# A change to a kernel

A Trainium2 kernel in raw Bass. Each change is traced through the code before it is run; then its result is given, and at the end why.

## The inputs

From the reference program:

~~~python
D_MODEL = 1024
BATCH = 1
SEQ = 1024
DEPTH = 1
DEC_BATCH = 8
DEC_SEQ = 1
PAST_LEN = 4096
PAGE_SIZE = 128
N_META = 16
SSD_HEADS = 8
SSD_HEAD_DIM = 64
SSD_WIDTH = SSD_HEADS * SSD_HEAD_DIM
SSD_GROUPS = 2
D_STATE = 64
CONV_W = 4
CONV_DIM = SSD_WIDTH + 2 * SSD_GROUPS * D_STATE
SSD_CHUNK = 128
MLA_HEADS = 8
QK_NOPE = 64
QK_ROPE = 32
QK_DIM = QK_NOPE + QK_ROPE
V_DIM = 64
MLA_WIDTH = MLA_HEADS * V_DIM
Q_LORA = 384
KV_LORA = 256
ROPE_THETA = 10000.0
Q_BLOCK = 128
ATTN_SCALE = QK_DIM ** -0.5
D_FF = -(-8 * D_MODEL // (3 * 256)) * 256
EPS = 1e-6
IN_COLS = SSD_WIDTH + CONV_DIM + SSD_HEADS + Q_LORA + KV_LORA + QK_ROPE
IN_SPLITS = (SSD_WIDTH, SSD_WIDTH + CONV_DIM, SSD_WIDTH + CONV_DIM + SSD_HEADS,
             SSD_WIDTH + CONV_DIM + SSD_HEADS + Q_LORA, IN_COLS - QK_ROPE)
kernel_name = 'hybrid_ssd_mla_meta_decoder_step'
~~~

The reference program's inputs, by name, type and shape:

~~~text
x_prompt: float32 [1, 1024, 1024]
x_sample: float32 [8, 1, 1024]
cache_kv_latent: float32 [1, 320, 128, 256]
cache_k_rope: float32 [1, 320, 128, 32]
state_conv: float32 [1, 8, 3, 768]
state_ssm: float32 [1, 8, 8, 64, 64]
page_table: int32 [8, 32]
meta_tokens: float32 [16, 1024]
attn_norm_g: float32 [1, 1024]
w_in: float32 [1, 1024, 1960]
conv_w: float32 [1, 4, 768]
conv_b: float32 [1, 768]
dt_bias: float32 [1, 8]
a_log: float32 [1, 8]
d_skip: float32 [1, 8]
ssd_norm_g: float32 [1, 512]
q_norm_g: float32 [1, 384]
w_uq: float32 [1, 384, 768]
kv_norm_g: float32 [1, 256]
w_ukv: float32 [1, 256, 1024]
q_head_g_nope: float32 [1, 64]
q_head_g_rope: float32 [1, 16]
k_head_g_nope: float32 [1, 64]
k_head_g_rope: float32 [1, 16]
mla_out_g: float32 [1, 512]
w_out: float32 [1, 1024, 1024]
ffn_norm_g: float32 [1, 1024]
w_gate: float32 [1, 1024, 2816]
w_up: float32 [1, 1024, 2816]
w_down: float32 [1, 2816, 1024]
~~~

## The kernel

This version passes the check below. Parts that the changes do not touch are left out, as marked.

~~~python
import math
from contextlib import ExitStack
import concourse.bass as bass
from concourse import mybir
F32 = mybir.dt.float32
F32R = mybir.dt.float32r
I32 = mybir.dt.int32
ALU = mybir.AluOpType
ACT = mybir.ActivationFunctionType
AXX = mybir.AxisListType.X
RMAX = bass.bass_isa.ReduceOp.max
ds = bass.ds
P = 128
D = 1024
KD = D // P
META = 16
SEQ = 1024
T = META + SEQ
NS = 8
TOK = T + NS
NT = SEQ // P
ODD = META + NS
SH, SP_, SN, SG = 8, 64, 64, 2
SW = SH * SP_
CONV = SW + 2 * SG * SN
CT = CONV // P
H, NOPE, ROPE, VD = 8, 64, 32, 64
HALF = ROPE // 2
QK = NOPE + ROPE
QL, KL = 384, 256
# ... lines 31 to 45 left out
class Steps:
    def __init__(self, sem, name):
        self.sem, self.name, self.base, self.n, self.loop = sem, name, 0, 0, None
# ... lines 49 to 51 left out
    def end(self, times):
        assert self.n - self.start == self.loop[1], (self.name, self.n - self.start)
# ... lines 54 to 64 left out
def bc(ap, n, axis):
    shape = list(ap.shape)
    shape.insert(axis, n)
    return ap.unsqueeze(axis).to_broadcast(shape)
def by_head(ap, width):
    return ap.rearrange("p (h d) -> p h d", d=width)
def tiles_block(nc, a, s, regions, loads):
    ctx = ExitStack()
    sb = lambda name, shape: ctx.enter_context(nc.sbuf_tensor("t_" + name, shape, F32))
    sems = []
    def sem(name):
        sems.append(nc.alloc_semaphore("t_" + name))
# ... lines 77 to 82 stand in the diff
    qn_g = sb("qn_g", [P, QL // P])
    kvn_g = sb("kvn_g", [P, KL])
    dt_b = sb("dt_b", [P, SH])
    neg_a = sb("neg_a", [P, SH])
    d_skip = sb("d_skip", [P, SH])
    gqk = sb("gqk", [QK, 1])
    gk = sb("gk", [QK, 1])
    cs = sb("cs", [P, NT + 1, 2 * HALF])
    ident = sb("ident", [P, P])
    upper = sb("upper", [P, P])
    ones = sb("ones", [P, P])
    mhalf = sb("mhalf", [P, 2 * H])
# ... lines 95 to 101 stand in the diff
    z = [sb(f"z{i}", [P, SW]) for i in range(2)]
    dq = [sb(f"dq{i}", [P, N_DQ]) for i in range(2)]
    kv = [sb(f"kv{i}", [P, N_KV]) for i in range(2)]
    junk = sb("junk", [P, D])
    junk_cl = sb("junk_cl", [P, QL + KL])
    junk_kr = sb("junk_kr", [P, ROPE])
    junk_y = sb("junk_y", [P, SW])
# ... lines 109 to 114 left out
    zex = sb("zex", [P, SW])
    xs = sb("xs", [P, SW])
# ... lines 117 to 121 left out
    seg = sb("seg", [P, SH, P])
    cbm = sb("cbm", [P, SG, P])
    xdt = sb("xdt", [P, SW])
# ... lines 125 to 149 stand in the diff
    gain_loaded = sem("gain_loaded")
    up_weights = sem("up_weights")
    names = """consts a_exp folded up_folded x_squared x_rstd x_normed xT_ready0 xT_ready1 xT_copied0 xT_copied1
# ... lines 153 to 159 left out
    q_normed k_normed qT_ready0 qT_ready1 kT_ready0 kT_ready1 qT_copied0 qT_copied1 kT_copied0 kT_copied1
    y_done y_squared y_rstd y_normed
    sconv_ready sconv_copied rawn_ready rawn_copied rawl_ready rawl_copied stout_ready stout_copied""".split()
# ... lines 163 to 170 stand in the diff
    def out(ins, name):
        ins.then_inc(S[name], 1)
    def rows(t):
# ... lines 174 to 177 left out
    def free(eng, name, t):
        if not (isinstance(t, int) and t <= 0):
            eng.wait_ge(stored[name], t * 16 + 16)
    block = ctx.enter_context(nc.Block())
    @block.sync
    def _(sp):
# ... lines 184 to 195 left out
        def store(t):
            if isinstance(t, int) and t == 0:
                pieces = [(0, META, 0, True), (META, ODD, T, False)]
# ... lines 199 to 202 left out
            for lo, hi, at, prompt in pieces:
                dst = a["kv_latent_prompt"][0, 0, ds(at, hi - lo), :] if prompt else a["kv_latent_sample"][0, :, 0, :]
                sp.dma_start(dst, lat[lo:hi, :]).then_inc(stored["lat"], 16)
            data("kr_done", t + 1)
            for lo, hi, at, prompt in pieces:
                dst = a["k_rope_prompt"][0, 0, ds(at, hi - lo), :] if prompt else a["k_rope_sample"][0, :, 0, :]
                sp.dma_start(dst, kr[lo:hi, :]).then_inc(stored["kr"], 16)
            data("v_copied", t + 1)
            for lo, hi, at, _ in pieces:
                sp.dma_start(s["v"][ds(at, hi - lo), :], v[lo:hi, :]).then_inc(stored["v"], 16)
            data("qT_copied1", t + 1)
            data("y_normed", t + 1)
            for lo, hi, at, _ in pieces[:1]:
                sp.dma_start(s["ys"][ds(at, hi - lo), :], ys[lo:hi, :]).then_inc(stored["ys"], 16)
            for lo, hi, at, _ in pieces:
                sp.dma_start(s["qT"][:, :, ds(at, hi - lo)].rearrange("h d t -> d h t"),
                             qT[:, :, lo:hi]).then_inc(stored["qT"], 16)
            data("kT_copied1", t + 1)
            for lo, hi, at, _ in pieces:
                sp.dma_start(s["kT"][:, :, ds(at, hi - lo)].rearrange("h d t -> d h t"),
                             kT[:, :, lo:hi]).then_inc(stored["kT"], 16)
# ... lines 224 to 246 left out
        sp.dma_start(s["s_z"], z[0][META:ODD, :]).then_inc(stored["odd"], 16)
        sp.wait_ge(S["xs_copied"], 1)
        sp.dma_start(s["s_x"], xs[META:ODD, :]).then_inc(stored["odd"], 16)
        sp.wait_ge(S["bn_copied"], 1)
        sp.dma_start(s["s_bc"], bn[META:ODD, :]).then_inc(stored["odd"], 16)
        sp.wait_ge(S["dt_done"], 1)
        sp.dma_start(s["s_dt"], dts[META:ODD, DT, :]).then_inc(stored["odd"], 16)
        sp.dma_start(s["s_dta"], dts[META:ODD, DTA, :]).then_inc(stored["odd"], 16)
        sp.wait_ge(S["rawn_copied"], 1)
        sp.dma_start(a["conv_sample"][0, :, 0:2, :], a["state_conv"][0, :, 1:3, :]).then_inc(last_stored, 16)
        sp.dma_start(a["conv_sample"][0, :, 2, :], rawn[META:ODD, :]).then_inc(last_stored, 16)
        sp.wait_ge(S["q_normed"], 1)
        sp.dma_start(s["s_q"], q[META:ODD, :, :]).then_inc(stored["odd"], 16)
        sp.wait_ge(S["k_normed"], 1)
        sp.wait_ge(S["kn_taken"], 1)
        sp.dma_start(s["s_k"], k[META:ODD, :, :]).then_inc(stored["odd"], 16)
# ... lines 263 to 269 left out
        sp.wait_ge(S["kv_ready"], NT + 1)
        for n in ("qT", "kT", "v"):
            sp.wait_ge(stored[n], 16 * (NT + 1))
        for t in range(loads.EARLY):
            loads.load(sp, t)
        store(8)
        sp.wait_ge(S["rawl_copied"], 1)
        sp.dma_start(a["conv_prompt"][0, 0, :, :], rawl[:, :]).then_inc(last_stored, 16)
        sp.wait_ge(S["stout_copied"], 1)
        for b2 in range(2):
            for g in range(SG):
# ... lines 281 to 291 stand in the diff
            pool_steps(pool, pool.tensor_tensor(out=src, in0=src, in1=eps[0:src.shape[0], 0:src.shape[1]], op=ALU.add))
            return pool.tensor_tensor(out=dst, in0=src, in1=mhalf[0:src.shape[0], 0:src.shape[1]], op=ALU.pow)
        def norm_x(t):
# ... lines 295 to 297 left out
        pool_steps(pool, pool.memset(ident[:, :], 0.0))
        pool_steps(pool, pool.affine_select(out=ident[:, :], in_=ident[:, :], compare_op=ALU.not_equal, fill=1.0,
                                            base=0, pattern=[[-1, P]], channel_multiplier=1))
        pool_steps(pool, pool.memset(upper[:, :], 1.0))
        pool.affine_select(out=upper[:, :], in_=upper[:, :], compare_op=ALU.is_ge, fill=0.0, base=0,
# ... lines 303 to 314 left out
        def rope(dst, src, tmp, t, R, heads):
            c, sn = cs_now[0:R, 0:HALF], cs_now[0:R, HALF:2 * HALF]
            if heads:
                c, sn = bc(c, H, 1), bc(sn, H, 1)
                x1, x2, d1, d2 = src[:, :, 0:HALF], src[:, :, HALF:ROPE], dst[:, :, 0:HALF], dst[:, :, HALF:ROPE]
            else:
                x1, x2, d1, d2 = src[:, 0:HALF], src[:, HALF:ROPE], dst[:, 0:HALF], dst[:, HALF:ROPE]
# ... lines 322 to 380 left out
    def _(act):
# ... lines 382 to 502 left out
        act.wait_ge(stored["odd"], 16 * N_ODD_STORES)
# ... lines 504 to 516 left out
    def _(dve):
# ... lines 518 to 539 left out
        def convolve(t, p):
            R = rows(t)
            odd = R == ODD
# ... lines 543 to 565 left out
        def iteration(t, p, ahead, after_it):
            R = rows(t)
            odd = R == ODD
# ... lines 569 to 648 left out
            if not odd:
                dve.wait_ge(stored["ys"], t * 16)
# ... lines 651 to 657 left out
        dve.wait_ge(stored["odd"], 16 * N_ODD_STORES)
# ... lines 659 to 666 left out
    def _(pe):
# ... lines 668 to 803 left out
        pe.wait_ge(S["qT_copied1"], NT + 1)
        turn([ps[0:3, 6 + n // 4, n % 4 * P:(n % 4 + 1) * P] for n in range(CT)],
             [raw[0][:, n, P:P + 3] for n in range(CT)], "rawl_ready")
        pe.wait_ge(S["kT_copied0"], NT + 1)
        turn([ps[:, 5, n * P:(n + 1) * P] for n in range(2)], [state[:, n * P:(n + 1) * P] for n in range(2)], "stout_ready")
    ctx.close()
    nc.clear_and_free_semaphores(sems)
# ... lines 811 to 813 left out
class Regions:
    def __init__(self, nc, ctx):
        self.nc = nc
        self.wide = self.arena(ctx, "wide", 2 * H * T)
        self.n_lo, self.w_lo = self.wide.part(0, H * T), self.wide.part(H * T, H * T)
    def arena(self, ctx, name, size):
        ctx.enter_context(self.nc.sbuf_tensor("r_" + name, [P, size], F32))
        return Arena(self.nc, self.nc.sbuf_base - 4 * size, size)
    def add(self, nc, ctx):
        self.n_hi = self.arena(ctx, "n_hi", KD * (SEQ + NS))
        self.w_hi = self.arena(ctx, "w_hi", KM * D)
        self.rows = self.arena(ctx, "rows", 2 * KD * P)
        sb = lambda name, shape: ctx.enter_context(nc.sbuf_tensor("r_" + name, shape, F32))
        self.mix_g, self.ffn_g, self.mhalf, self.eps = sb("mix_g", [P, KM]), sb("ffn_g", [P, KD]), sb("mhalf", [P, 2]), sb("eps", [P, 2])
        self.ident = self.w_lo.views(KM * D)("ident", [P, P])
class Arena:
    def __init__(self, nc, base, size):
        self.nc, self.base, self.size = nc, base, size
    def part(self, at, size):
        return Arena(self.nc, self.base + 4 * at, size)
    def views(self, at=0):
        def view(name, shape, dt=F32):
            nonlocal at
            begin, at = at, at + (math.prod(shape[1:]) + 7) // 8 * 8
            assert at <= self.size, (name, at, self.size)
            return self.nc.alloc_sbuf_tensor_at(name, shape, dt, offset=self.base + 4 * begin)
        return view
class QkvLoads:
    EARLY = 4
    def __init__(self, nc, ctx, s, regions):
        self.s = s
# ... lines 845 to 851 stand in the diff
        return NT - t
    def load(self, sp, t):
        cols = slice(t * P, min(T, (t + 1) * P))
        n = cols.stop - cols.start
        done = self.loaded[self.load_of[t]]
        sp.dma_start(self.k[:, :, cols], self.s["kT"][:, :, cols].rearrange("h d t -> d h t")).then_inc(done, 16)
        sp.dma_start(self.q[:, :, cols], self.s["qT"][:, :, cols].rearrange("h d t -> d h t")).then_inc(done, 16)
        sp.dma_start(self.v[0:n, self.slot(t), :], self.s["v"][cols, :]).then_inc(done, 16)
class OutWeights:
    def __init__(self, nc, ctx, regions):
        sem = lambda name: ctx.enter_context(nc.semaphore("w_" + name))
        self.raw = regions.w_lo.views()("w_raw", [P, KM, D])
        self.hi, self.lo = regions.w_hi.views()("w_hi", [P, KM, D], F32R), regions.w_lo.views()("w_lo", [P, KM, D], F32R)
        rows = regions.rows.views()
        self.ys = [rows(f"m_ys{i}", [P, SW]) for i in range(2)]
        self.at = [rows(f"m_at{i}", [P, H * VD]) for i in range(2)]
        self.lo_by_pool, self.lo_by_dve = (0, 1, 2, 4, 6), (3, 5, 7)
        self.loaded, self.hi_done, self.gains_loaded = sem("loaded"), sem("hi_done"), sem("gains_loaded")
        self.lo_done = [sem(f"lo_done{i}") for i in range(2)]
        self.rows_loaded = [sem(f"rows_loaded{i}") for i in range(2)]
    def load_rows(self, sp, s, i, t):
        R, row, att_row = (NS, T, SEQ) if t == 0 else (P, (t - 1) * P + META, (t - 1) * P)
        sp.dma_start(self.ys[i % 2][0:R, :], s["ys"][row:row + R, :]).then_inc(self.rows_loaded[i % 2], 16)
# ... lines 875 to 877 left out
    def low(self, eng, k):
        eng.wait_ge(self.hi_done, k + 1)
        eng.tensor_tensor(out=self.lo[:, k, :], in0=self.raw[:, k, :], in1=self.hi[:, k, :].bitcast(F32),
                          op=ALU.subtract).then_inc(self.lo_done[k in self.lo_by_dve], 1)
# ... lines 882 to 884 left out
class Pages:
    def __init__(self, nc, ctx, a, s, regions):
        sb = lambda name, shape, dt=F32: ctx.enter_context(nc.sbuf_tensor("p_" + name, shape, dt))
        sem = lambda name: ctx.enter_context(nc.semaphore("p_" + name))
        self.a, self.s = a, s
        self.ids = sb("ids", [1, NS * NPG], I32)
        self.latn = [region.views()(f"p_latn{i}", [P, NPG, KL]) for i, region in enumerate((regions.w_hi, regions.n_hi))]
        self.krn = [sb(f"krn{i}", [P, NPG, ROPE]) for i in range(2)]
        self.wk = sb("wk", [P, 2, H * NOPE])
        self.ident = sb("ident", [P, P])
        self.qn = sb("qn", [NOPE, H, NS])
        self.qr = sb("qr", [P, H, NS])
        self.ids_loaded, self.w_loaded = sem("ids_loaded"), sem("w_loaded")
        self.lat_loaded = [[sem(f"lat_loaded{i}{g}") for g in range(NG)] for i in range(2)]
    def load_ids_and_weights(self, sp):
# ... lines 900 to 903 left out
        sp.dma_start(self.qn[:, :, :], self.s["qT"][:, 0:NOPE, T:TOK].rearrange("h d b -> d h b")).then_inc(self.w_loaded, 16)
        for j in range(GP):
            sp.dma_start(self.qr[j * ROPE:(j + 1) * ROPE, :, :],
                         self.s["qT"][:, NOPE:QK, T:TOK].rearrange("h d b -> d h b")).then_inc(self.w_loaded, 16)
        sp.wait_ge(self.ids_loaded, 16)
    def load(self, sp, b, p):
        for pg in range(NPG):
            with sp.register(f"page{b}_{pg}") as reg:
                sp.reg_load(reg, self.ids[0:1, ds(b * NPG + pg, 1)])
                page = sp.snap(reg, min_val=0, max_val=self.a["cache_kv_latent"].shape[1] - 1)
                for dst, src in ((self.latn, "cache_kv_latent"), (self.krn, "cache_k_rope")):
                    sp.dma_start(dst[p][:, pg, :],
                                 self.a[src][0, ds(page, 1), :, :].rearrange("o t d -> (o t) d")).then_inc(
                                     self.lat_loaded[p][pg // GP], 16)
# ... lines 918 to 924 stand in the diff
    for t in range(NT):
        nh = {0: 8, 1: 4, 2: 2, 3: 2}.get(t, 1)
        units += [(t, list(range(h, h + nh))) for h in range(0, H, nh)]
    for u, at in enumerate((39, 43)):
        units.insert(at, (NT, list(range(u * HT, (u + 1) * HT))))
    K = len(units)
    first_unit = [min(n for n in range(K) if units[n][0] == t) for t in range(NT)]
    last_unit = [max(n for n in range(K) if units[n][0] == t) for t in range(NT)]
    tails = [n for n in range(K) if units[n][0] == NT]
    assert all(n % 2 == 1 for n in tails)
    jobs = []
    for t in range(NT):
# ... lines 937 to 942 left out
    ps = ctx.enter_context(nc.psum_tensor("a_ps", [P, 8, 512], F32))
    flat = ps[:, :, :].rearrange("p b c -> p (b c)")
    q, k, v = qkv.q, qkv.k, qkv.v
    prob = [sb(f"prob{i}", [P, T]) for i in range(2)]
# ... lines 947 to 952 left out
    lsum = [sb(f"lsum{t}", [P, H]) for t in range(NT)]
    ltail = sb("ltail", [P, H // HT])
    att = sb("att", [P, NT, H * VD])
# ... lines 956 to 958 left out
    ident = pages.ident
    loaded, load_of, loads = qkv.loaded, qkv.load_of, qkv.counts
    consts, scores_ready, max_ready, exp_done = [
        sem(n) for n in ("consts", "scores_ready", "max_ready", "exp_done")]
# ... lines 963 to 968 left out
    block = ctx.enter_context(nc.Block())
# ... lines 970 to 992 left out
    def is_tail(n):
        return units[n][0] == NT
# ... lines 995 to 1003 stand in the diff
            sp.wait_ge(att_done, outputs(last_unit[t]))
            sp.dma_start(s["att"][t * P + lo - META:(t + 1) * P - META, :], att[lo:P, t, :]).then_inc(att_stored, 16)
        for u in range(H // HT):
            sp.wait_ge(att_done, outputs(tails[u]))
            for j in range(HT):
                h = u * HT + j
                sp.dma_start(s["att"][SEQ - META:SEQ, h * VD:(h + 1) * VD],
                             atail[j * QT + QT - META:(j + 1) * QT, u, :]).then_inc(att_stored, 16)
        sp.wait_ge(att_stored, 16 * (NT + H))
    @block.gpsimd
    def _(pool):
        pool_steps(pool, pool.memset(ident[:, :], 0.0))
        pool_steps(pool, pool.affine_select(out=ident[:, :], in_=ident[:, :], compare_op=ALU.not_equal, fill=1.0,
                                            base=0, pattern=[[-1, P]], channel_multiplier=1))
        pool_steps(pool, pool.memset(mask[:, :], 0.0))
        pool_steps(pool, pool.affine_select(out=mask[:, :], in_=mask[:, :], compare_op=ALU.is_ge, fill=NEG,
                                            base=0, pattern=[[-1, P]], channel_multiplier=1))
        pool_steps(pool, pool.memset(tmask[:, :], 0.0))
        for j in range(HT):
            own = slice(j * QT, (j + 1) * QT)
            ins = pool.affine_select(out=tmask[own, :], in_=tmask[own, :], compare_op=ALU.is_ge, fill=NEG,
                                     base=META - QT, pattern=[[-1, META]], channel_multiplier=1)
        ins.then_inc(consts, 1)
    @block.vector
    def _(dve):
# ... lines 1029 to 1055 left out
        def finish(j):
# ... lines 1057 to 1061 left out
            dve.tensor_tensor(out=by_head(att[:, t, cols], VD), in0=by_head(ps[:, BACK_BANK, 0:len(heads) * VD], VD),
                              in1=bc(l, VD, 2), op=ALU.mult).then_inc(att_done, 1)
# ... lines 1064 to 1082 left out
    def _(act):
        def exps(n):
# ... lines 1085 to 1095 left out
            ins.then_inc(exp_done, 1)
# ... lines 1097 to 1115 left out
    def _(pe):
        def scores(n):
            if n >= 2:
                pe.wait_ge(exp_done, n - 1)
            if not is_tail(n):
                t, heads = units[n]
                at, W = places(n)
                if n == first_unit[t]:
                    pe.wait_ge(loaded[load_of[t]], loads[load_of[t]])
# ... lines 1125 to 1129 left out
            else:
                u = tails.index(n)
                lo = 1536 * (n % 2)
                pe.wait_ge(loaded[load_of[NT]], loads[load_of[NT]])
# ... lines 1134 to 1142 left out
        def turn(n):
            pe.wait_ge(exp_done, n + 1)
# ... lines 1145 to 1179 left out
        def back(j):
# ... lines 1181 to 1183 left out
            for w in range(len(heads_of(j)) // 2):
                ins = pe.transpose(ps[:, BACK_BANK, w * P:(w + 1) * P], oT[j % 4][:, w, :], ident[:, :])
            ins.then_inc(back_ready, 1)
        def tail_values(n):
            u = tails.index(n)
            pe.wait_ge(oT_copied, sum(job[-1] < n for job in jobs))
            def weigh(b, w, src):
                for i in range(HT):
                    h = u * HT + i
                    ins = pe.matmul(ps[i * QT:(i + 1) * QT, O_BANK, 0:VD], src[0:w, i * QT:(i + 1) * QT],
                                    v[0:w, qkv.slot(b), h * VD:(h + 1) * VD], start=(b == 0), stop=(b == NT))
                return ins
            pe.wait_ge(copied[0], first_turns(n))
            pe.transpose(ps[0:META, 6, 0:P], prob[n % 2][:, SEQ:T], ident[:, :]).then_inc(turned[0], 1)
# ... lines 1198 to 1203 left out
            weigh(NT, META, ptl).then_inc(o_ready, 1)
        pe.wait_ge(consts, 2)
        for n in range(K + BACK):
# ... lines 1207 to 1211 left out
                scores(n)
            if n - 2 in ending:
                values(ending[n - 2])
# ... lines 1215 to 1226 stand in the diff
        self.rs, self.krs = tail("s_b_rs", [P, NPG, H]), tail("s_b_krs", [P, NPG])
        self.scs = [tail(f"s_b_scs{i}", [P, P]) for i in range(2)]
        self.mxp, self.mx8, self.mxd = tail("s_b_mxp", [P, H]), tail("s_b_mx8", [H, 1]), tail("s_b_mxd", [H, H])
        self.lp, self.ol, self.oLT = tail("s_b_lp", [P, H]), tail("s_b_ol", [P, KL]), tail("s_b_oLT", [P, 2, H, NS])
        self.m_all, self.l_all = tail("s_b_m_all", [1, NS * H]), tail("s_b_l_all", [1, NS * H])
        self.ones8, self.ones, self.sel = tail("s_b_ones8", [H, P]), tail("s_b_ones", [P, 1]), tail("s_b_sel", [P, H])
        self.wv = tail("s_b_wv", [P, 2, H * VD])
        self.q1, self.k1 = tail("s_b_q1", [NS, H, QK]), tail("s_b_k1", [NS, H, QK])
        self.gq, self.gk = tail("s_b_gq", [NS, QK]), tail("s_b_gk", [NS, QK])
        self.v1, self.oup = tail("s_b_v1", [NS, H * VD]), tail("s_b_oup", [NS, H * VD])
# ... lines 1237 to 1242 stand in the diff
    merge_in merge_exp att_done
    dec_done xd_done u_done h1_done hc_done sy_done y_gated y_squared y_rstd y_normed m_saved""".split()
        self.S = {n: sem(n) for n in names}
        self.pool_steps, self.dve_steps = Steps(sem("pool_steps"), "samples pool"), Steps(sem("dve_steps"), "samples dve")
    def out(self, ins, name):
        ins.then_inc(self.S[name], 1)
# ... lines 1249 to 1252 left out
    def load_new(self, sp):
# ... lines 1254 to 1259 left out
        sp.dma_start(self.v1[:, :], s["v"][T:TOK, :]).then_inc(self.new_loaded, 16)
# ... lines 1261 to 1270 left out
    def store(self, sp):
        sp.wait_ge(self.S["att_done"], 1)
        sp.dma_start(self.s["att"][SEQ:SEQ + NS, :], self.oup[:, :]).then_inc(self.stored, 16)
# ... lines 1274 to 1297 left out
        S, ps, ssq, sraw, rs, steps = self.S, self.ps, self.ssq[p], self.sraw[p], self.rs, self.dve_steps
# ... lines 1299 to 1337 left out
    def merge(self, dve):
        S, steps, row = self.S, self.dve_steps, lambda i: self.mg[:, i, :]
# ... lines 1340 to 1350 left out
        dve.wait_ge(S["up_ready"], 1)
# ... lines 1352 to 1380 left out
    def up(self, pe):
# ... lines 1382 to 1387 left out
        self.out(ins, "up_ready")
def samples_block(nc, a, s, pages, regions, weights, d):
    ctx = ExitStack()
    sb = lambda name, shape, dt=F32: ctx.enter_context(nc.sbuf_tensor("s_b_" + name, shape, dt))
    sem = lambda name: ctx.enter_context(nc.semaphore("s_" + name))
    HP = d.HP
    BH = NS * SH
    ps = d.ps
    latn, krn, lat_loaded, w_loaded, ids_loaded = pages.latn, pages.krn, pages.lat_loaded, pages.w_loaded, pages.ids_loaded
    wk, qn, qr = pages.wk, pages.qn, pages.qr
    latT = [sb(f"latT{i}", [P, 2, GP, P]) for i in range(2)]
    krT = [sb(f"krT{i}", [GP * ROPE, P]) for i in range(2)]
# ... lines 1400 to 1407 left out
    krsq = sb("krsq", [P, NPG, ROPE])
    krs = sb("krs", [P, NPG])
    ssq, rs, sraw, prob, scs = d.ssq, d.rs, d.sraw, d.prob, d.scs
    ident, mhalf, eps = regions.ident, regions.mhalf, regions.eps
    at_state = regions.w_lo.views()
    h0, u0 = at_state("s_b_h0", [BH, SP_, SN]), at_state("s_b_u0", [BH, SP_, SN])
    xb, Bs, Cs = sb("xb", [BH, SP_]), sb("Bs", [BH, SN]), sb("Cs", [BH, SN])
    xd = sb("xd", [BH, SP_])
    sy = sb("sy", [BH, SP_])
# ... lines 1417 to 1423 stand in the diff
    out = d.out
    def after(eng, name, n):
# ... lines 1426 to 1428 left out
    def _(sp):
        ukv = a["w_ukv"][0].rearrange("(c p) (h x) -> p c h x", p=P, x=NOPE + VD)
        sp.dma_start(h0[:, :, :], a["state_ssm"][0].rearrange("b h p n -> (b h) p n")).then_inc(ssd_loaded, 16)
        sp.dma_start(xb[:, :], s["s_x"].rearrange("b (h p) -> (b h) p", p=SP_)).then_inc(ssd_loaded, 16)
        for r in range(4):
            for dst, lo in ((Bs, 0), (Cs, P)):
                sp.dma_start(dst[r:BH:4, :], s["s_bc"][:, lo:lo + P].rearrange("b (g n) -> b g n", n=SN)).then_inc(ssd_loaded, 16)
        sp.dma_start(dt1[:, :], s["s_dt"].rearrange("b h -> (b h)").unsqueeze(1)).then_inc(ssd_loaded, 16)
        sp.dma_start(dta[:, :], s["s_dta"].rearrange("b h -> (b h)").unsqueeze(1)).then_inc(ssd_loaded, 16)
        for b in range(NS):
            sp.dma_start(dsk[b * SH:(b + 1) * SH, :], a["d_skip"].rearrange("o h -> h o")).then_inc(ssd_loaded, 16)
        sp.dma_start(zn[:, :], s["s_z"]).then_inc(ssd_loaded, 16)
        d.load_new(sp)
        for m in range(1, NS // 2):
            for p in range(2):
# ... lines 1444 to 1446 left out
                pages.load(sp, b, p)
                if b == 2:
                    sp.wait_ge(S["sy_done"], 1)
                    sp.wait_ge(y_stored, 16)
                    for k in range(KM):
                        sp.dma_start(weights.raw[:, k, :], a["w_out"][0, k * P:(k + 1) * P, :]).then_inc(weights.loaded, 16)
                if b == 3:
# ... lines 1454 to 1460 left out
                    sp.dma_start(regions.ffn_g[:, :], a["ffn_norm_g"][0].rearrange("(k p) -> p k", p=P)).then_inc(weights.gains_loaded, 16)
        sp.wait_ge(S["y_normed"], 1)
        sp.dma_start(s["ys"][T:TOK, :], yn[:, :]).then_inc(d.stored, 16)
        sp.wait_ge(d.stored, 16)
# ... lines 1465 to 1467 left out
    def _(act):
# ... lines 1469 to 1481 left out
        def slot(b, p, g, ahead, behind):
# ... lines 1483 to 1501 left out
            if b == NS - 1 and g in (5, 6):
                if g == 5:
                    act.wait_ge(weights.loaded, 16 * KM)
# ... lines 1505 to 1512 left out
        for g in range(NG):
            slot(0, 0, g, True, False)
            if g == 1:
                act.wait_ge(ssd_loaded, 16 * N_SSD)
# ... lines 1517 to 1531 left out
    def _(pool):
# ... lines 1533 to 1557 left out
        pool.affine_select(out=ident[:, :], in_=ident[:, :], compare_op=ALU.not_equal, fill=1.0,
                           base=0, pattern=[[-1, P]], channel_multiplier=1)
        pool_steps(pool, pool.memset(d.sel[:, :], 0.0))
        for j in range(4):
            pool_steps(pool, pool.affine_select(out=d.sel[:, :], in_=d.sel[:, :], compare_op=ALU.not_equal, fill=1.0,
                                                base=-HP * j, pattern=[[-1, H]], channel_multiplier=1))
# ... lines 1564 to 1569 left out
        for g in range(NG):
            slot(0, 0, g, True, False)
            if g == 1:
                pool.wait_ge(ssd_loaded, 16 * N_SSD)
# ... lines 1574 to 1584 left out
        pool.dma_start(a["ssm_sample"][0].rearrange("b h p n -> (b h) p n"), h0[:, :, :]).then_inc(y_stored, 16)
# ... lines 1586 to 1590 left out
        pool.wait_ge(y_stored, 16)
        pool.dma_start(s["s_y"].rearrange("b (h p) -> (b h) p", p=SP_), sy[:, :]).then_inc(y_stored, 16)
        for g in range(NG):
            slot(NS - 1, 1, g, g + 1 < NG, True)
            if g == 0:
                pool.wait_ge(y_stored, 32)
                pool.dma_start(yn[:, :], s["s_y"]).then_inc(y_loaded, 16)
# ... lines 1598 to 1602 left out
    def _(dve):
# ... lines 1604 to 1670 left out
        for g in range(NG):
# ... lines 1672 to 1674 left out
            if g == 2:
                dve.wait_ge(y_loaded, 16)
# ... lines 1677 to 1765 left out
class UpWeights:
    def __init__(self, nc, ctx, regions):
        sem = lambda name: ctx.enter_context(nc.semaphore("u_" + name))
        self.halves = regions.arena(ctx, "halves", 4 * KM * P)
        at_first, at_second = self.halves.views(), regions.w_hi.views()
        self.raw = regions.rows.views()("gu_raw", [P, 2, KD, P])
        self.hi, self.lo = [], []
        for i, view in enumerate((at_first, at_second)):
            self.hi.append(view(f"f_gu_hi{i}", [P, 2, KD, P], F32R))
            self.lo.append(view(f"f_gu_lo{i}", [P, 2, KD, P], F32R))
        self.loaded, self.hi_done, self.lo_done = sem("loaded"), sem("hi_done"), sem("lo_done")
    def load(self, sp, a, col):
        for j, w in enumerate(("w_gate", "w_up")):
            sp.dma_start(self.raw[:, j, :, :], a[w][0, :, ds(col, P)].rearrange("(k p) c -> p k c", p=P)).then_inc(self.loaded, 16)
    def high(self, act, f, p, j):
        act.activation(self.hi[p][:, j, :, :], self.raw[:, j, :, :], ACT.Copy).then_inc(self.hi_done, 1)
    def low(self, pool, f, p, j):
        pool.wait_ge(self.hi_done, f * 2 + j + 1)
        pool.tensor_tensor(out=self.lo[p][:, j, :, :], in0=self.raw[:, j, :, :], in1=self.hi[p][:, j, :, :].bitcast(F32),
                           op=ALU.subtract).then_inc(self.lo_done, 1)
def mixing_block(nc, a, s, h, nT_hi, nT_lo, up, regions, weights, d):
    ctx = ExitStack()
    sb = lambda name, shape, dt=F32: ctx.enter_context(nc.sbuf_tensor("m_" + name, shape, dt))
    sem = lambda name: ctx.enter_context(nc.semaphore("m_" + name))
    ps = d.ps
    AW = H * VD
    LAST = NT
    mix_g, ffn_g, mhalf, eps, ident = regions.mix_g, regions.ffn_g, regions.mhalf, regions.eps, regions.ident
    ys, at = weights.ys, weights.at
# ... lines 1795 to 1806 left out
    S = {x: sem(x) for x in names}
    pool_steps, dve_steps = Steps(sem("pool_steps"), "mixing pool"), Steps(sem("dve_steps"), "mixing dve")
    block = ctx.enter_context(nc.Block())
    def out(ins, name):
        ins.then_inc(S[name], 1)
# ... lines 1812 to 1821 left out
    def _(sp):
        sp.dma_start(h[:, 1, :], a["x_prompt"][0, 0:P, :]).then_inc(x_loaded[0], 16)
        sp.dma_start(h[:, 2:NT + 1, :], a["x_prompt"][0, P:SEQ, :].rearrange("(t p) d -> p t d", p=P)).then_inc(x_loaded[1], 16)
        sp.dma_start(h[0:NS, 0, :], a["x_sample"].rearrange("b s d -> (b s) d")).then_inc(x_loaded[1], 16)
        for i in range(2, NT + 1):
# ... lines 1827 to 1830 left out
            if i == LAST:
                sp.wait_ge(d.stored, 32)
            sp.wait_ge(S["atT_ready"], i - 1)
            weights.load_rows(sp, s, i, tile(i))
        sp.wait_ge(S["atT_ready"], NT + 1)
# ... lines 1836 to 1865 left out
    def _(act):
# ... lines 1867 to 1884 left out
        for i in range(NT + 1):
# ... lines 1886 to 1896 left out
            if i == LAST:
                act.wait_ge(up.loaded, 32)
# ... lines 1899 to 1906 left out
    def _(dve):
# ... lines 1908 to 1918 left out
        def residual(i):
# ... lines 1920 to 1923 left out
            rows_ = h[0:R, tile(i), :].rearrange("p (c n) -> p c n", c=2)
# ... lines 1925 to 1968 left out
        dve.wait_ge(d.stored, 32)
# ... lines 1970 to 1982 left out
    def _(pe):
# ... lines 1984 to 2044 left out
        for i in range(NT + 1):
            project(i)
    ctx.close()
def ffn_block(nc, a, ps, h, nT_hi, nT_lo, up, regions):
    ctx = ExitStack()
    sb = lambda name, shape, dt=F32: ctx.enter_context(nc.sbuf_tensor("f_" + name, shape, dt))
    sem = lambda name: ctx.enter_context(nc.semaphore("f_" + name))
    KF = FF // P
    PARTS = KF // 2
    COLS = SEQ + NS
    NC = 3
    W = COLS // NC
    TILES = NT + 1
    start = sb("start", [P, 2])
    down_parts, hid_parts = regions.w_hi.views(4 * KD * P), regions.w_lo.views()
    gu_hi, gu_lo, gu_loaded = up.hi, up.lo, up.loaded
# ... lines 2061 to 2067 left out
    n_s, nv_s = at_last("f_n_s", [NS, D]), at_last("f_nv_s", [P, KD, NS])
    st_s = sb("st_s", [NS, 2])
    hid_s = [sb(f"hid_s{i}", [P, 2, CG]) for i in range(2)]
# ... lines 2071 to 2077 stand in the diff
    block = ctx.enter_context(nc.Block())
    def out(ins, name):
        ins.then_inc(S[name], 1)
# ... lines 2081 to 2092 left out
    def _(sp):
# ... lines 2094 to 2098 left out
        def load_down(i):
            row = i * 2 * P if known(i) else sp.snap(i * 2 * P)
            if not (known(i) and i == 0):
                sp.wait_ge(S["wd_lo_done"], i)
# ... lines 2103 to 2110 left out
        for t in range(TILES):
            if t == 0:
                sp.wait_ge(S["sample_done"], 1)
                sp.dma_start(a["y_sample"][:, 0, :], h[0:NS, 0, :]).then_inc(y_stored, 16)
            else:
                sp.wait_ge(S["h_added"], (PARTS - 1) * TILES + t + 3)
                sp.dma_start(a["y_prompt"][0, (t - 1) * P:t * P, :], h[:, t, :]).then_inc(y_stored, 16)
        sp.wait_ge(y_stored, 16 * TILES)
    @block.gpsimd
    def _(pool):
# ... lines 2121 to 2123 left out
        def part(i, q):
            for fi in range(2):
# ... lines 2126 to 2128 left out
                if fi == 1:
                    pool.wait_ge(S["wd_hi_done"], i + 1)
                    out(pool.tensor_tensor(out=wd_lo[:, :, :], in0=wd_raw[:, :, :], in1=wd_hi[:, :, :].bitcast(F32),
                                           op=ALU.subtract), "wd_lo_done")
                for c in range(NC):
                    cols = slice(c * W, (c + 1) * W)
                    pool.wait_ge(S["hid_hi_done"], f * NC + c + 1)
# ... lines 2136 to 2140 left out
        pool.wait_ge(S["s_squared"], 1)
        pool_steps(pool, pool.tensor_tensor(out=st_s[:, 0:1], in0=st_s[:, 0:1], in1=regions.eps[0:NS, 0:1], op=ALU.add))
        out(pool.tensor_tensor(out=st_s[:, 1:2], in0=st_s[:, 0:1], in1=regions.mhalf[0:NS, 0:1], op=ALU.pow), "s_rstd")
# ... lines 2144 to 2146 left out
        for j in range(4):
            pool_steps(pool, pool.affine_select(out=sum_s[:, j % 2, :], in_=sum_s[:, j % 2, :], compare_op=ALU.not_equal,
                                                fill=1.0, base=-CG * j, pattern=[[-1, NS]], channel_multiplier=1))
# ... lines 2150 to 2154 left out
    def _(act):
        def high_up(f, p):
            act.wait_ge(gu_loaded, (f + 1) * 32)
            if not (known(f) and f < 2):
                act.wait_ge(S["up_ready"], (f - 1) * NC)
            for j in range(2):
                up.high(act, f, p, j)
        def part(i, q):
            for fi in range(2):
# ... lines 2164 to 2166 left out
                for c in range(NC):
                    cols = slice(c * W, (c + 1) * W)
                    act.wait_ge(S["gate_ready"], f * NC + c + 1)
                    if not (known(f) and f == 0):
                        act.wait_ge(S["hid_lo_done"], f * NC + c - 2)
                        if c == NC - 1:
                            act.wait_ge(S["hid_s_done"], f)
                    out(act.activation(e[c][:, :], ps[:, 2 * ((fi + c) % 2), 0:W], ACT.Exp, scale=-1.0), "exp_done")
                    if fi == 1 and c == 0:
                        act.wait_ge(wd_loaded, (i + 1) * 16)
                        if not (known(i) and i == 0):
                            act.wait_ge(S["down_ready"], i * TILES)
                        out(act.activation(wd_hi[:, :, :], wd_raw[:, :, :], ACT.Copy), "wd_hi_done")
# ... lines 2180 to 2186 stand in the diff
        part(PARTS - 1, 0)
    @block.vector
    def _(dve):
        def add_down(i, q):
            for t in range(TILES):
# ... lines 2192 to 2198 left out
                if known(i) and i == PARTS - 1 and t == 3:
                    dve.wait_ge(S["sample_ready"], 1)
                    rows_ = h[0:NS, 0, :].rearrange("p (c n) -> p c n", c=2)
                    out(dve.tensor_tensor(out=rows_, in0=ps[0:NS, 0:2, :], in1=rows_, op=ALU.add), "sample_done")
                rows_ = h[0:R, t, :].rearrange("p (c n) -> p c n", c=2)
                bank = 4 + 2 * ((q + t) % 2)
                out(dve.tensor_tensor(out=rows_, in0=ps[0:R, bank:bank + 2, :], in1=rows_, op=ALU.add), "h_added")
        def part(i, q):
            for fi in range(2):
# ... lines 2208 to 2210 left out
                for c in range(NC):
                    bank = 2 * ((fi + c) % 2)
                    dve.wait_ge(S["exp_done"], f * NC + c + 1)
# ... lines 2214 to 2216 left out
                    dve.wait_ge(S["up_ready"], f * NC + c + 1)
                    out(dve.tensor_tensor(out=e[c][:, :], in0=ps[:, bank + 1, 0:W], in1=e[c][:, :], op=ALU.mult), "v_ready")
                    if c == NC - 1:
                        dve.wait_ge(S["consts"], 1)
# ... lines 2221 to 2236 stand in the diff
    def _(pe):
        def hidden(f, fi):
            for c in range(NC):
                cols = slice(c * W, (c + 1) * W)
                bank = 2 * ((fi + c) % 2)
# ... lines 2242 to 2253 stand in the diff
                    for k in range(KD):
                        for w, x in ((gu_hi, nT_hi), (gu_hi, nT_lo), (gu_lo, nT_hi)):
                            ins = pe.matmul(ps[:, bank + j, 0:W], w[fi][:, j, k, :], x[:, k, cols],
                                            start=(k == 0 and w is gu_hi and x is nT_hi), stop=(k == KD - 1 and w is gu_lo))
                    out(ins, name)
        def down(i, q):
# ... lines 2260 to 2268 left out
            pe.wait_ge(S["wd_lo_done"], i + 1)
            pe.wait_ge(S["hid_lo_done"], (i + 1) * 2 * NC)
# ... lines 2271 to 2293 left out
def program(nc, a):
    d = lambda name, shape: nc.dram_tensor(name, shape, F32, kind="Internal").ap()
    s = {
        "ys": d("s_ys", (TOK, SW)), "v": d("s_v", (TOK, SW)), "qT": d("s_qT", (H, QK, TOK)), "kT": d("s_kT", (H, QK, TOK)),
        "s_z": d("s_z", (NS, SW)), "s_x": d("s_x", (NS, SW)), "s_bc": d("s_bc", (NS, 2 * P)),
        "att": d("s_att", (SEQ + NS, H * VD)), "s_dt": d("s_dt", (NS, SH)), "s_dta": d("s_dta", (NS, SH)), "s_y": d("s_y", (NS, SW)), "s_q": d("s_q", (NS, H, QK)), "s_k": d("s_k", (NS, H, QK)),
    }
    with nc.allow_non_contiguous_dma(reason="small vectors into columns"):
        with ExitStack() as kept, ExitStack() as both:
            regions = Regions(nc, kept)
            qkv = QkvLoads(nc, kept, s, regions)
            tiles_block(nc, a, s, regions, qkv)
            regions.add(nc, kept)
# ... lines 2307 to 2315 stand in the diff
            nT_hi, nT_lo = (region.views()(name, [P, KD, SEQ + NS], F32R)
                            for name, region in (("nT_hi", regions.n_hi), ("nT_lo", regions.n_lo)))
            mixing_block(nc, a, s, h, nT_hi, nT_lo, up, regions, weights, d)
            both.close()
            ffn_block(nc, a, ps, h, nT_hi, nT_lo, up, regions)
    return s
_OUTS = [
    ("y_prompt", (1, SEQ, D)), ("y_sample", (NS, 1, D)), ("kv_latent_prompt", (1, 1, T, KL)),
    ("k_rope_prompt", (1, 1, T, ROPE)), ("conv_prompt", (1, 1, 3, CONV)), ("ssm_prompt", (1, 1, SH, SP_, SN)),
    ("kv_latent_sample", (1, NS, 1, KL)), ("k_rope_sample", (1, NS, 1, ROPE)), ("conv_sample", (1, NS, 3, CONV)),
    ("ssm_sample", (1, NS, SH, SP_, SN)),
]
def rope_table(np):
    pos = np.zeros((P, NT + 1), np.float32)
    pos[0:META, 0] = np.arange(META)
    pos[META:ODD, 0] = NPG * PAGE
    pos[:, 1:] = META + np.arange(SEQ).reshape(NT, P).T
    inv = np.float32(10000.0) ** (-np.arange(HALF, dtype=np.float32) * np.float32(2.0 / ROPE))
# ... lines 2334 to 2350 left out
~~~

## The check

Each version is built for the chip and then run in the instruction-level simulator with its race detector on. The run must end, and the outputs must be finite and agree with the reference within bounds. A version can fail by a data race, a semaphore race, a deadlock, NaN or inf, wrong values, a read of memory that it has not written, or a refusal by the build. The simulator fills memory that was never written with NaN and refuses most reads of bytes that still belong to an earlier tile. The race detector takes semaphore waits and drains, with what follows from them, as order. Queue order serves between TensorE's matmuls and transposes, except in the row-tile case below; on another engine it does not order a compute instruction's write after an earlier compute instruction's read, whatever the distance. It also counts as data races, when nothing orders them, two engines on one PSUM bank and 32-partition quadrant, reads included; two matmuls from different row tiles of one tiling mode into one bank and quadrant; and two Pool instructions in which different Q7 cores both read or both write the same 16 partitions, the cores being counted from each operand's start partition. A wait on an engine's compute instruction covers its earlier compute instructions. Most reads of SBUF or PSUM bytes last written under another tensor's name are refused, padding included.

## Change 1, to the kernel above

~~~diff
--- before.py
+++ after.py
@@ -77,6 +77,10 @@
         return sems[-1]
     ps = ctx.enter_context(nc.psum_tensor("t_ps", [P, 8, 512], F32))
     w_in = regions.wide.views()("t_w_in", [P, KD, IN])
+    stout, rawl = sb("stout", [P, 2, P]), sb("rawl", [3, CONV])
+    ys, lat, kr, v = sb("ys", [P, SW]), sb("lat", [P, KL]), sb("kr", [P, ROPE]), sb("v", [P, SW])
+    qT, kT = sb("qT", [QK, H, P]), sb("kT", [QK, H, P])
+    assert nc.sbuf_base <= regions.wide.base + 4 * (2 * H * T + KD * (SEQ + NS))
     w_uq = sb("w_uq", [P, QL // P, H * QK])
     w_ukv = sb("w_ukv", [P, KL // P, H * (NOPE + VD)])
     attn_g = sb("attn_g", [P, KD])
@@ -95,7 +99,6 @@
     eps = sb("eps", [P, 2 * H])
     cs_now = sb("cs_now", [P, 2 * HALF])
     state = sb("state", [P, 4 * SP_])
-    stout = sb("stout", [P, 2, P])
     x = [sb(f"x{i}", [P, D]) for i in range(2)]
     xT = sb("xT", [P, KD, P])
     raw = [sb(f"raw{i}", [P, CT, 3 + P]) for i in range(2)]
@@ -125,25 +128,18 @@
     xw = sb("xw", [P, SW])
     dx = sb("dx", [P, SW])
     y = sb("y", [P, SW])
-    ys = sb("ys", [P, SW])
     cq = sb("cq", [P, QL])
-    lat = sb("lat", [P, KL])
-    kr = sb("kr", [P, ROPE])
     krt = sb("krt", [P, 4, HALF])
     clT = sb("clT", [P, 5, P])
     q = sb("q", [P, H, QK])
     qsq = sb("qsq", [P, H, QK])
     k = sb("k", [P, H, QK])
     ksq = sb("ksq", [P, H, NOPE])
-    v = sb("v", [P, SW])
     rp = sb("rp", [P, 4, H, HALF])
-    qT = sb("qT", [QK, H, P])
-    kT = sb("kT", [QK, H, P])
     sconv = sb("sconv", [N_TAPS, CONV])
     sT = sb("sT", [P, CT, N_TAPS])
     conv_w, conv_b = sT[:, :, CW0:CW0 + 4], sT[:, :, CW0 + 4]
     rawn = sb("rawn", [ODD, CONV])
-    rawl = sb("rawl", [3, CONV])
     V, AV, U, W, LN, W1, DT, DTA, ACS, EACS, DIN, DEC, DLAST = range(13)
     weights = [sem(f"weights{i}") for i in range(KD)]
     smalls = sem("smalls")
@@ -163,8 +159,8 @@
     S = {n: sem(n) for n in names}
     x_loaded = [sem(f"x_loaded{i}") for i in range(2)]
     sample_loaded = sem("sample_loaded")
-    stored = {n: sem("stored_" + n) for n in "ys lat kr qT kT v odd".split()}
-    last_stored = sem("last_stored")
+    stored = {**loads.stored, "odd": sem("stored_odd")}
+    last_stored = loads.last_stored
     act_steps = Steps(sem("act_steps"), "act")
     dve_steps = Steps(sem("dve_steps"), "dve")
     pool_steps = Steps(sem("pool_steps"), "pool")
@@ -281,11 +277,7 @@
                 h0 = g * 4 + b2 * 2
                 sp.dma_start(a["ssm_prompt"][0, 0, h0:h0 + 2, :, :].rearrange("h p n -> (h p) n"),
                              stout[:, b2, g * SN:(g + 1) * SN]).then_inc(last_stored, 16)
-        sp.wait_ge(last_stored, 16 * 7)
         sp.wait_ge(stored["odd"], 16 * N_ODD_STORES)
-        sp.wait_ge(stored["ys"], 16 * (NT + 1))
-        for n in ("lat", "kr", "qT", "kT", "v"):
-            sp.wait_ge(stored[n], 16 * (NT + 2))
     @block.gpsimd
     def _(pool):
         def rstd(dst, src):
@@ -845,7 +837,10 @@
         self.q, self.k = regions.n_lo.views()("a_q", [QK, H, T]), regions.w_lo.views()("a_k", [QK, H, T])
         size = 4 * (NT + 1) * H * VD
         self.v = nc.alloc_sbuf_tensor_at("a_v", [P, NT + 1, H * VD], F32, offset=nc.sbuf_top // 32 * 32 - size)
-        self.loaded = [ctx.enter_context(nc.semaphore(f"a_loaded{t}")) for t in range(5)]
+        sem = lambda name: ctx.enter_context(nc.semaphore(name))
+        self.loaded = [sem(f"a_loaded{t}") for t in range(5)]
+        self.stored = {n: sem("t_stored_" + n) for n in "ys lat kr qT kT v".split()}
+        self.last_stored = sem("t_last_stored")
         self.load_of = [0, 1, 2, 3, 3] + [4] * (NT - 4)
         self.counts = [3 * 16 * self.load_of.count(i) for i in range(5)]
     def slot(self, t):
@@ -918,7 +913,10 @@
 def attention_block(nc, s, pages, regions, qkv):
     ctx = ExitStack()
     sb = lambda name, shape, dt=F32: ctx.enter_context(nc.sbuf_tensor("a_" + name, shape, dt))
-    sem = lambda name: ctx.enter_context(nc.semaphore("a_" + name))
+    sems = []
+    def sem(name):
+        sems.append(nc.alloc_semaphore("a_" + name))
+        return sems[-1]
     HT = 4
     QT = 32
     units = []
@@ -995,9 +993,16 @@
     @block.sync
     def _(sp):
         for t in range(qkv.EARLY, NT + 1):
+            if t == NT - 1:
+                for name in ("qT", "kT", "v"):
+                    sp.wait_ge(qkv.stored[name], 16 * (NT + 2))
             qkv.load(sp, t)
         pages.load_ids_and_weights(sp)
         pages.load(sp, 0, 0)
+        sp.wait_ge(qkv.last_stored, 16 * 7)
+        sp.wait_ge(qkv.stored["ys"], 16 * (NT + 1))
+        for name in ("lat", "kr"):
+            sp.wait_ge(qkv.stored[name], 16 * (NT + 2))
         pages.load(sp, 1, 1)
         for t in range(NT):
             lo = META if t == 0 else 0
@@ -1215,12 +1220,13 @@
             if n - 2 in tails:
                 tail_values(n - 2)
     ctx.close()
+    nc.clear_and_free_semaphores(sems)
 class Decode:
-    def __init__(self, nc, ctx, a, s, ps, pages, regions):
+    def __init__(self, nc, ctx, a, s, pages, regions):
         sem = lambda name: ctx.enter_context(nc.semaphore("s_" + name))
         tail = regions.n_lo.views()
         self.HP = HP = 32
-        self.a, self.s, self.ps, self.latn, self.ident = a, s, ps, pages.latn, regions.ident
+        self.a, self.s, self.latn, self.ident = a, s, pages.latn, regions.ident
         self.prob = tail("s_b_prob", [P, NPG, HP])
         self.ssq = [tail(f"s_b_ssq{i}", [P, NPG, H]) for i in range(2)]
         self.sraw = [tail(f"s_b_sraw{i}", [P, NPG, H]) for i in range(2)]
@@ -1237,6 +1243,7 @@
         self.mg = tail("s_b_mg", [NS, 10, H])
         self.yn, self.zn = tail("s_b_yn", [NS, SW]), tail("s_b_zn", [NS, SW])
         self.new_loaded, self.ml_moved, self.stored = sem("new_loaded"), sem("ml_moved"), sem("stored")
+        self.ssd_loaded, self.y_stored, self.y_loaded = [sem(n) for n in "ssd_loaded y_stored y_loaded".split()]
         names = """consts wk_hi_done wk_lo_done h_done l_done sum_done ln_done wkT_ready wkT_copied qabs_ready qabs_copied qrope_copied qab_ready t_ready tc_ready
     tc_copied k_ready sq_done red_done sc_ready sc_copied scT_ready sraw_done krsq_done krs_done ssq_done rs_ready
     f2_done mxT_ready mxd_ready mxa_ready f3_done prob_ready lp_ready o_ready ol_copied oT_ready oT_copied up_ready
@@ -1417,7 +1424,7 @@
     dt1, dta, dec, dsk = sb("dt1", [BH, 1]), sb("dta", [BH, 1]), sb("dec", [BH, 1]), sb("dsk", [BH, 1])
     yn, zn, yj = d.yn, d.zn, sb("yj", [NS, SW])
     ysm = sb("ysm", [NS, 4])
-    ssd_loaded, y_stored, y_loaded = [sem(n) for n in "ssd_loaded y_stored y_loaded".split()]
+    ssd_loaded, y_stored, y_loaded = d.ssd_loaded, d.y_stored, d.y_loaded
     S, pool_steps, dve_steps = d.S, d.pool_steps, d.dve_steps
     N_W, N_SSD = 3 + GP, 1 + 1 + 8 + 2 + 8 + 1
     block = ctx.enter_context(nc.Block())
@@ -2071,7 +2078,7 @@
     acc_s = sb("acc_s", [P, 512])
     sum_s = sb("sum_s", [P, 2, NS])
     wd_loaded, y_stored = sem("wd_loaded"), sem("y_stored")
-    names = """h_s_done s_squared s_rstd s_normed s_turned s_kept nT_s_done wd_hi_done wd_lo_done gate_ready up_ready exp_done v_ready hid_hi_done hid_lo_done
+    names = """s_by_dve s_squared s_rstd s_turned wd_hi_done wd_lo_done gate_ready up_ready exp_done v_ready hid_hi_done hid_lo_done
     down_ready h_added consts hid_s_done sample_ready sample_done""".split()
     S = {x: sem(x) for x in names}
     dve_steps, pool_steps = Steps(sem("dve_steps"), "ffn dve"), Steps(sem("pool_steps"), "ffn pool")
@@ -2180,7 +2187,7 @@
                     act.wait_ge(S["v_ready"], f * NC + c + 1)
                     out(act.activation(hid_hi[q][:, fi, cols], e[c][:, :], ACT.Copy), "hid_hi_done")
         up.high(act, 0, 0, 1)
-        act.wait_ge(S["h_s_done"], 1)
+        act.wait_ge(S["s_by_dve"], 1)
         out(act.activation(n_s[:, :], h[0:NS, 0, :], ACT.Square, scale=D ** -0.5, accum_out=st_s[:, 0:1]), "s_squared")
         parts_in_loop(act, part, PARTS - 2)
         part(PARTS - 2, 1)
@@ -2221,16 +2228,16 @@
                         dve.wait_ge(S["v_ready"], f * NC + c + 1)
                         out(dve.tensor_scalar(hid_s[q][:, fi, 0:NS], e[c][:, W - NS:W], 1.0, None, ALU.mult), "hid_s_done")
         rows_ = h[0:NS, 0, :].rearrange("p (c n) -> p c n", c=2)
-        out(dve.tensor_tensor(out=rows_, in0=ps[0:NS, 2:4, :], in1=rows_, op=ALU.add), "h_s_done")
+        out(dve.tensor_tensor(out=rows_, in0=ps[0:NS, 2:4, :], in1=rows_, op=ALU.add), "s_by_dve")
         dve.wait_ge(S["s_rstd"], 1)
-        out(dve.tensor_scalar(n_s[:, :], h[0:NS, 0, :], st_s[:, 1:2], None, ALU.mult), "s_normed")
+        out(dve.tensor_scalar(n_s[:, :], h[0:NS, 0, :], st_s[:, 1:2], None, ALU.mult), "s_by_dve")
         dve.wait_ge(S["s_turned"], 1)
         out(dve.tensor_tensor(out=nv_s[:, :, :], in0=ps[:, 6, 0:KD * NS].rearrange("p (k r) -> p k r", k=KD),
-                              in1=bc(regions.ffn_g[:, :], NS, 2), op=ALU.mult), "s_kept")
-        dve.wait_ge(S["s_kept"], 1)
+                              in1=bc(regions.ffn_g[:, :], NS, 2), op=ALU.mult), "s_by_dve")
+        dve.wait_ge(S["s_by_dve"], 3)
         dve_steps(dve, dve.tensor_scalar(nT_hi[:, :, SEQ:SEQ + NS], nv_s[:, :, :], 1.0, None, ALU.mult))
         out(dve.tensor_tensor(out=nT_lo[:, :, SEQ:SEQ + NS], in0=nv_s[:, :, :], in1=nT_hi[:, :, SEQ:SEQ + NS].bitcast(F32),
-                              op=ALU.subtract), "nT_s_done")
+                              op=ALU.subtract), "s_by_dve")
         parts_in_loop(dve, part, PARTS, dve_steps, 4 * 3 * NC)
         add_down(PARTS - 1, 0)
     @block.tensor
@@ -2242,12 +2249,12 @@
                 if not (known(f) and f * NC + c < 2):
                     pe.wait_ge(S["v_ready"], f * NC + c - 1)
                 if known(f) and f == 0 and c == 1:
-                    pe.wait_ge(S["s_normed"], 1)
+                    pe.wait_ge(S["s_by_dve"], 2)
                     for k in range(KD):
                         ins = pe.transpose(ps[:, 6, k * NS:(k + 1) * NS], n_s[:, k * P:(k + 1) * P], regions.ident[0:NS, 0:NS])
                     out(ins, "s_turned")
                 if known(f) and f == 0 and c == NC - 1:
-                    pe.wait_ge(S["nT_s_done"], 1)
+                    pe.wait_ge(S["s_by_dve"], 4)
                 for j, name in enumerate(("gate_ready", "up_ready")):
                     if c == 0:
                         pe.wait_ge(up.lo_done, f * 2 + j + 1)
@@ -2307,9 +2314,10 @@
             weights = OutWeights(nc, kept, regions)
             with ExitStack() as early:
                 pages = Pages(nc, early, a, s, regions)
+                d = Decode(nc, both, a, s, pages, regions)
                 attention_block(nc, s, pages, regions, qkv)
                 ps = kept.enter_context(nc.psum_tensor("sm_ps", [P, 8, 512], F32))
-                d = Decode(nc, both, a, s, ps, pages, regions)
+                d.ps = ps
                 samples_block(nc, a, s, pages, regions, weights, d)
             up = UpWeights(nc, kept, regions)
             h = kept.enter_context(nc.sbuf_tensor("h", [P, NT + 1, D], F32))
~~~

### Trace

1. The hunks, in order.
 - `tiles_block` top: `stout, rawl, ys, lat, kr, v, qT, kT` move directly behind `wide`, with an assert on their end.
 - Their old lines go; `rawn` stays near the end of the tiles allocation.
 - `stored` (except `odd`) and `last_stored` come from `loads`.
 - The tiles sync program loses its final waits on `last_stored`, `ys`, `lat`, `kr`, `qT`, `kT`, `v`.
 - `QkvLoads` creates those seven semaphores in `kept`.
 - Attention semaphores become allocated ones, cleared after `ctx.close()`.
 - Attention sync gains the waits: qT/kT/v before load 7, the rest before `pages.load(sp, 1, 1)`.
 - `Decode` is built before attention, `d.ps` is set later, and three semaphores move into it.
 - FFN: `h_s_done`, `s_normed`, `s_kept` and `nT_s_done` fold into `s_by_dve`, counts 1 to 4.

2. Do the moved buffers fit the region? Floats per partition: stout 256, rawl 768, ys 512, lat 256, kr 32, v 512, qT 1024, kT 1024, total 4384. `n_hi` is 8*1032 = 8256 floats and is the first arena that `regions.add` takes after `wide`. The assert holds, and the moved buffers lie wholly inside `n_hi`.

3. Who writes `n_hi` next? `pages.latn[1]` is `regions.n_hi.views()`, 32*256 = 8192 floats, filled by `pages.load(sp, 1, 1)`. `latn[0]` is in `w_hi`, `a_q` in `n_lo`, `a_k` in `w_lo`, `a_v` at the top. Before the (1,1) load, sync waits qT/kT/v at 160 (at t == 7), then last_stored 112, ys 144, lat and kr 160. Every moved buffer is covered by one of these.

4. Are the counts right? Tile 0 stores two pieces and tiles 1 to 8 one each: 10 stores, 160. `ys` uses `pieces[:1]`: 9 stores, 144. `last_stored` receives conv_sample 2, conv_prompt 1 and stout 4: 7, or 112. All agree.

5. DRAM loads in attention. Tile 8 is stored at columns 912 to 1039. Loads 4, 5 and 6 read columns 512 to 895, produced by tiles up to 7 (784 to 911). Those are waited by `16 * (NT + 1)` inside the tiles block, when exactly 9 stores had been issued. Load 7 reads 896 to 1023 and needs tile 8; `if t == NT - 1` waits 160 first. Load 8 and the `T:TOK` reads follow it. Ordered.

6. Clears. The tiles list no longer holds the semaphores with stores in flight; `odd` is in it and is still waited to `16 * N_ODD_STORES`. In attention `att_stored` reaches 16*(8+8) = 256, matching `16 * (NT + H)`. Page and load semaphores are outside the cleared list. How the clear is implemented is not printed.

7. Which source buffers depended on the removed waits? Listing the SBUF sources behind `last_stored`: `rawl`, `stout`, and `sp.dma_start(a["conv_sample"][0, :, 2, :], rawn[META:ODD, :]).then_inc(last_stored, 16)`. The third source is `rawn`, and the diff leaves it as `rawn = sb("rawn", [ODD, CONV])`, the last buffer of the printed list, far from `n_hi`. In the old code `sp.wait_ge(last_stored, 16 * 7)` ended this read before the block closed. The only printed wait on it is now in attention sync, after loads 4 to 8 and the (0,0) pages.

8. Does another wait cover the read? The later `s_q` and `s_k` stores go to `stored["odd"]`, which is waited. The Trainium skill's DMA page says completion is not FIFO per issuing engine: a later DMA's full count says nothing about an earlier one's other engines. So the `odd`, `qT` and `ys` counts finish the `rawn` read only on the SDMA engines that those later stores use. Lines 224 to 246 and 263 to 269 are left out; the printed lines show no earlier wait on `last_stored`.

9. Does attention write those bytes? Tiles layout in bytes: wide 66560, moved set 17536, w_uq 9216, w_ukv 8192, constants and state about 5100, x 8192, xT 4096, raw 6288, z 4096, dq and kv about 5400, the junk set 8832, zex and xs 4096, seg/cbm/xdt 7168, xw/dx/y 6144, cq through rp about 17700, sconv 3072. `rawn` therefore starts near 182000 plus left-out buffers, and is 3072 bytes long.

10. Attention layout: wide 66560, n_hi 33024, w_hi 32768, rows 8192, gains about 130, pages about 14300, so its own buffers start near 155000. `prob` takes 8320, to about 163300. Next come left-out lines with `oT` and the turned probabilities, then `att` of 8*512*4 = 16384 bytes. With some kilobytes for turned blocks, `att` spans roughly 175000 to 193000. That range probably crosses `rawn`; the exact address cannot be formed because both layouts have omitted parts.

11. Are such writes ordered by the new wait? `finish` on the vector engine writes `att` after exponentials and back-transposes, which hang on `loaded[...]`. Sync issues every one of those loads before `sp.wait_ge(qkv.last_stored, 16 * 7)`. No chain runs from the `rawn` DMA through `last_stored` to a vector, scalar or tensor instruction of attention. If nothing else covers that read, any attention buffer over partitions 16 to 23 of that address is an unordered write against it.

12. Would values go wrong? The store is issued around tile 0, many tiles before attention, so it has very likely landed. The fault would appear as a detector finding, not as wrong data.

13. `Decode` built early: its tensors are views in `n_lo`, first written in samples, after `a_q` is dead. `self.ps` is used only in methods called after `d.ps = ps`. Its semaphores: 53 names plus 8. With 12, 7 and 18 others that is 98 before attention's own, under the 256 on the core, of which some are reserved, unless the left-out names are very many.

14. FFN counts. The vector engine increments to 1; scalar waits 1 and squares; pool gives `s_rstd`; vector writes `n_s`, giving 2; tensor waits 2 and turns; vector writes `nv_s`, giving 3, and waits 3; after `nT_lo`, 4, on which tensor waits. Each increment follows the wait before it, so no threshold can be met by another increment.

15. Weighing. The moved buffers, DRAM loads, clears and FFN counts all close. What stays open is `rawn`: its store lost the wait that ended it, and it was not moved into the protected area. The forecast is a data race between the `conv_sample` DMA's read and an attention write on the same bytes. The doubt is whether the omitted layouts really overlap, and whether an omitted line waits for it.

Verdict before the run: it fails with a data race (chance of passing: 42 in 100).

### Result

The version passed the check. It also gave the right result on a Trainium2 chip.

## Why change 1 passed

A near version failed with a semaphore race:

~~~text
SemaphoreRace: PE (I-11470) increments semaphore 147:s_wkT_ready from 0 to 1 but is not ordered after Pool (I-5984), which cleared it: on hardware the increment may land before that and be discarded.
~~~

From that version to this one:

~~~diff
--- before.py
+++ after.py
@@ -1223,9 +1223,9 @@
     nc.clear_and_free_semaphores(sems)
 class Decode:
-    def __init__(self, nc, ctx, a, s, ps, pages, regions):
+    def __init__(self, nc, ctx, a, s, pages, regions):
         sem = lambda name: ctx.enter_context(nc.semaphore("s_" + name))
         tail = regions.n_lo.views()
         self.HP = HP = 32
-        self.a, self.s, self.ps, self.latn, self.ident = a, s, ps, pages.latn, regions.ident
+        self.a, self.s, self.latn, self.ident = a, s, pages.latn, regions.ident
         self.prob = tail("s_b_prob", [P, NPG, HP])
         self.ssq = [tail(f"s_b_ssq{i}", [P, NPG, H]) for i in range(2)]
@@ -1244,4 +1244,5 @@
         self.yn, self.zn = tail("s_b_yn", [NS, SW]), tail("s_b_zn", [NS, SW])
         self.new_loaded, self.ml_moved, self.stored = sem("new_loaded"), sem("ml_moved"), sem("stored")
+        self.ssd_loaded, self.y_stored, self.y_loaded = [sem(n) for n in "ssd_loaded y_stored y_loaded".split()]
         names = """consts wk_hi_done wk_lo_done h_done l_done sum_done ln_done wkT_ready wkT_copied qabs_ready qabs_copied qrope_copied qab_ready t_ready tc_ready
     tc_copied k_ready sq_done red_done sc_ready sc_copied scT_ready sraw_done krsq_done krs_done ssq_done rs_ready
@@ -1424,5 +1425,5 @@
     yn, zn, yj = d.yn, d.zn, sb("yj", [NS, SW])
     ysm = sb("ysm", [NS, 4])
-    ssd_loaded, y_stored, y_loaded = [sem(n) for n in "ssd_loaded y_stored y_loaded".split()]
+    ssd_loaded, y_stored, y_loaded = d.ssd_loaded, d.y_stored, d.y_loaded
     S, pool_steps, dve_steps = d.S, d.pool_steps, d.dve_steps
     N_W, N_SSD = 3 + GP, 1 + 1 + 8 + 2 + 8 + 1
@@ -2314,7 +2315,8 @@
             with ExitStack() as early:
                 pages = Pages(nc, early, a, s, regions)
+                d = Decode(nc, both, a, s, pages, regions)
                 attention_block(nc, s, pages, regions, qkv)
                 ps = kept.enter_context(nc.psum_tensor("sm_ps", [P, 8, 512], F32))
-                d = Decode(nc, both, a, s, ps, pages, regions)
+                d.ps = ps
                 samples_block(nc, a, s, pages, regions, weights, d)
             up = UpWeights(nc, kept, regions)
~~~

The easiest break is the new `nc.clear_and_free_semaphores(sems)` at the end of `attention_block`. It clears and frees the attention semaphores, and whatever is allocated next may receive those indices. Such an index is safe only if its first increment is ordered after the clear. That rule comes from the message: otherwise the increment "may land before that and be discarded".

In the near version `Decode(nc, both, a, s, ps, pages, regions)` stood after `attention_block`, so its semaphores were allocated after the free. PE (I-11470) raised `s_wkT_ready`, index 147, unordered after Pool (I-5984), which had cleared it. The message does not name the clearing call; attention's is the likely one, since moving the construction ahead of that block removed the failure.

Here `d = Decode(nc, both, a, s, pages, regions)` comes before `attention_block`. Its semaphores are already held, so they cannot take an index attention frees. `ssd_loaded`, `y_stored` and `y_loaded` move into `Decode` for the same reason, and `d.ps = ps` supplies PSUM later. Indices that the tiles block freed are safe, because `nc.all_engine_barrier()` follows the clear at the end of `tiles_block`.

The starting kernel also built `Decode` after attention, but its attention semaphores were context-managed and this clear call was absent.

The trace in hindsight. Step 13 went wrong by omission. It treated "`Decode` built early" as a question of tensors, PSUM and a total of 98 semaphores, and never asked which indices a later allocation would get. Step 6 closed the clears because "Page and load semaphores are outside the cleared list", without following the freed indices to their next owner. The new clear call and the moved constructor together show this.

Steps 7 to 11 led to the false forecast. The facts about `rawn` stand: it was not moved, and its `last_stored` wait now follows the attention loads. Step 10 turned two incomplete layouts into "probably crosses", step 11 found no chain "through `last_stored`" and left open whether something else covers that read, and step 15 rested the verdict on the two. The checker reported no race. Whether the bytes do not overlap or some order covers the read is not shown by this run. The skill's statement that DMA completion is not FIFO per issuing engine, used in step 8, is not refuted by it.

To carry over. When a change adds a clear-and-free of semaphores at the end of a block, check which semaphores are allocated after it and whether their first increment on each engine is ordered after the clear; allocating them before the block's own semaphores avoids the reuse.
